# A change to a kernel

A Trainium2 kernel in raw Bass. Each change is traced through the code before it is run; then its result is given, and at the end why.

## The inputs

From the reference program:

~~~python
D_MODEL = 1024
BATCH = 1
SEQ = 256
DEPTH = 2
CHUNK = 64
Q_BLOCK = 128
ROPE_THETA = 500000.0
HEAD_DIM = 64
MLA_HEADS = 8
DIFF_HEADS = 4
FOX_HEADS = 4
D_MIX = (MLA_HEADS + DIFF_HEADS + FOX_HEADS) * HEAD_DIM
MLA_Q_RANK = 384
MLA_KV_RANK = 256
MLA_NOPE = 64
MLA_ROPE = 32
MLA_V = HEAD_DIM
DIFF_QK = HEAD_DIM // 2
DIFF_V = HEAD_DIM
DIFF_ROT = DIFF_QK // 4
DIFF_W = DIFF_HEADS * HEAD_DIM
FOX_W = FOX_HEADS * HEAD_DIM
IN_SPLITS = (MLA_Q_RANK, MLA_KV_RANK, MLA_ROPE,
             DIFF_W, DIFF_W, DIFF_W,
             FOX_W, FOX_W, FOX_W, FOX_HEADS)
IN_COLS = MLA_Q_RANK + MLA_KV_RANK + MLA_ROPE + 3 * DIFF_W + 3 * FOX_W + FOX_HEADS
N_EXPERTS = 16
N_GROUPS = 4
GROUP_SIZE = N_EXPERTS // N_GROUPS
TOP_K = 2
D_EXPERT = 512
DEEPNORM_ALPHA = (2 * DEPTH) ** 0.25
DEEPNORM_BETA = (8 * DEPTH) ** -0.25
LN_EPS = 1e-5
RMS_EPS = 1e-6
NEG_INF = -1e30
F32 = jnp.float32
D_FF = 2816
FFN_RESIDUAL = 0.5
SSD_HEADS = 16
SSD_HEAD_DIM = 64
SSD_GROUPS = 2
WINDOW = 128
def setup_inputs(seed=0):
    out = dict(first_inputs(seed))
    for name, value in second_inputs(seed + 1).items():
        if name != "x":
            out[name + "_2"] = value
    return out
def setup_inputs(seed=0):
    import zlib
    import numpy as np
    out = dict(_drawn_inputs(seed))
    spreads = {}
    factors = {'mla_q_norm_g': 8.0,
     'mla_kv_norm_g': 3.213,
     'diff_lam_k1': 3.323,
     'diff_subln_g': 2.715,
     'mem_norm_2': 7.332,
     'mem_knorm_2': 8.0,
     'ssd_conv_b_2': 3.858,
     'attn_bqkv_2': 4.569,
     'attn_qnorm_2': 7.84,
     'attn_knorm_2': 8.0,
     'attn_sinks_2': 18.825,
     'attn_bo_2': 4.142,
     'xattn_norm_2': 8.0,
     'xattn_qnorm_2': 8.0}
    for name, (base, spread) in spreads.items():
        noise = np.random.default_rng([zlib.crc32(name.encode()), seed]).standard_normal(out[name].shape)
        drawn = base * np.exp(spread * noise) if base else spread * noise
        out[name] = jnp.asarray(drawn.astype(out[name].dtype))
    for name, factor in factors.items():
        out[name] = (out[name] * factor).astype(out[name].dtype)
    return out
~~~

## The kernel

This version passes the check below. Parts that the changes do not touch are left out, as marked.

~~~python
from collections import Counter, namedtuple
from contextlib import ExitStack
import math
import numpy as np
import concourse.bass as bass
from concourse import mybir
F32 = mybir.dt.float32
F32R = mybir.dt.float32r
I32 = mybir.dt.int32
ACT = mybir.ActivationFunctionType
ALU = mybir.AluOpType
AXX = mybir.AxisListType.X
D, T, DEPTH, HD = 1024, 256, 2, 64
# ... lines 14 to 22 left out
IN_COLS = sum(IN_PARTS.values())
# ... lines 24 to 45 left out
    hi = (np.asarray(x, np.float32).view(np.uint32) & 0xFFFFF000).view(np.float32)
# ... lines 47 to 114 left out
        for k0 in range(0, kt, per):
# ... lines 116 to 258 left out
    def tick(self, *keys, sem=None, by=1):
        sem = sem or self.name
        self.n[sem] += by
        for key in keys:
            self.K.at[key] = Mark(sem, self.n[sem])
        return self.K.sem[sem], by
# ... lines 265 to 267 left out
    def need(self, *keys):
        out = []
        for key in keys:
            if key is None or self.dry:
                continue
            if isinstance(key, list):
                out += self.need(*key)
                continue
            sem, value = key if isinstance(key, Mark) else self.K.at[key]
            if value > self.seen.get(sem, 0):
                self.seen[sem] = value
                out.append((self.K.sem[sem], value))
        return out
# ... lines 281 to 293 left out
        after = Counter(c.n)
# ... lines 295 to 337 left out
def mixed(main, side, places):
    at = 0
    for place in places:
        while at < place:
            next(main)
            at += 1
        next(side)
    run(side)
    run(main)
# ... lines 347 to 359 left out
def bc(ap, axis, n):
    ap = ap.unsqueeze(axis)
    shape = list(ap.shape)
    shape[axis] = n
    return ap.broadcast_to(shape)
def r3(ap, b):
    return ap.rearrange("p (a b) -> p a b", b=b)
def even_odd(ap, w):
    return ap.rearrange("p (s b d) -> p b s d", b=2, d=w)
PAIRS = [(0, 1), (2, 3)]
class Kernel:
# ... lines 371 to 375 left out
        self.hi = [sb(f"hi{i}", CW, F32R) for i in range(NR)]
        self.lo = [sb(f"lo{i}", CW, F32R) for i in range(NR)]
        self.thi = sb("thi", 8 * T, F32R)
        self.tlo = sb("tlo", 8 * T, F32R)
# ... lines 380 to 382 left out
        self.gb_ = sb("gb_", 2 * D)
# ... lines 384 to 386 left out
        self.maskr = sb("maskr", 640, F32R)
# ... lines 388 to 390 left out
        self.scr = sb("scr", SCR)
        self.scr_r = nc.alloc_sbuf_tensor_at("scr_r", [128, SCR], F32R, offset=nc.sbuf_base - 4 * SCR)
        self.rw = self.rows[:, row_len("swa") - 128:row_len("swa")]
        self.bank = [ctx.enter_context(nc.psum_tensor(f"bank{i}", [128, 512], F32)) for i in range(8)]
# ... lines 395 to 427 left out
    def room(self, at, n, count=None):
        if count is None:
            return self.scr[:, at:at + n]
        return [self.scr[:, at + i * n:at + (i + 1) * n] for i in range(count)]
# ... lines 432 to 452 left out
                *c.tick(("hi", i, p), sem="hi"))
# ... lines 454 to 464 left out
                *c.tick(("lo", i, p), sem="lo"))
    def pieces(self, c, name, Kd, N, wide=512, part=slice(None)):
        kt = Kd // 128
        for n0, w, k0, n in plan_moving(Kd, N, wide)[part]:
# ... lines 469 to 471 left out
    def rounded(key):
        return tuple({"lo": "hi", "qlo": "qhi"}.get(x, x) for x in key)
    def moving_pe(self, t, c, S, name, Kd, N, ready, free, src=None, turned=False, pairs=PAIRS, wide=512, quarters=None,
                  part=slice(None)):
        thi, tlo = src or (self.thi, self.tlo)
# ... lines 477 to 480 left out
        for n0, w, k0, n in plan:
# ... lines 482 to 533 left out
    def pair_pe(self, t, c, S, name, f, bank, ready, free, turned=False):
        i = c.chunk(name)
        hi, lo = self.hi[i % NR], self.lo[i % NR]
# ... lines 537 to 557 left out
        hi, lo = self.hi[i % NR], self.lo[i % NR]
# ... lines 559 to 571 left out
    def turn_pe(self, t, c, S, tag, src, kts, ready, free, b0=4, strip=None):
        strip = strip or (lambda tt, k: src(tt)[:, k * 128:(k + 1) * 128])
        for n, k0 in enumerate(range(0, kts, 2)):
            kk = min(2, kts - k0)
            bank = self.bank[b0 + n % 4]
            for w in c.need(ready, free[n]):
                t.wait_ge(*w)
            for j in range(kk):
                for tt in range(2):
                    m = t.transpose(bank[:, j * T + tt * 128:j * T + tt * 128 + 128],
                                    strip(tt, k0 + j), self.ident)
            m.then_inc(*c.tick((S, tag, "tp", n)))
    def turn_act(self, a, c, S, tag, kts, scale=None, free=None, hi=None, b0=4, part=slice(None), wrap=4):
        hi = self.thi if hi is None else hi
        for n, k0 in [*enumerate(range(0, kts, 2))][part]:
            kk = min(2, kts - k0)
            bank = self.bank[b0 + n % wrap]
            for w in c.need((S, tag, "tp", n), free):
                a.wait_ge(*w)
            if scale is None:
                a.activation(hi[:, k0 * T:(k0 + kk) * T], bank[:, :kk * T], ACT.Copy).then_inc(
                    *c.tick((S, tag, "hi", n)))
            else:
                for j in range(kk):
                    a.activation(hi[:, (k0 + j) * T:(k0 + j + 1) * T], bank[:, j * T:(j + 1) * T], ACT.Copy,
                                 scale=self.vec(scale, k0 + j)).then_inc(*c.tick((S, tag, "hi", n)))
    def turn_dve(self, v, c, S, tag, kts, scale=None, free=None, hi=None, lo=None, b0=4, part=slice(None), wrap=4):
        hi = self.thi if hi is None else hi
        lo = self.tlo if lo is None else lo
        for n, k0 in [*enumerate(range(0, kts, 2))][part]:
            kk = min(2, kts - k0)
            bank = self.bank[b0 + n % wrap]
            for w in c.need((S, tag, "hi", n), free):
                v.wait_ge(*w)
            if scale is None:
                sl = slice(k0 * T, (k0 + kk) * T)
                v.tensor_tensor(lo[:, sl], bank[:, :kk * T], hi[:, sl].bitcast(F32), ALU.subtract).then_inc(
                    *c.tick((S, tag, "lo", n)))
            else:
                for j in range(kk):
                    sl = slice((k0 + j) * T, (k0 + j + 1) * T)
                    v.scalar_tensor_tensor(lo[:, sl], bank[:, j * T:(j + 1) * T], self.vec(scale, k0 + j),
                                           hi[:, sl].bitcast(F32), ALU.mult, ALU.subtract).then_inc(
                        *c.tick((S, tag, "lo", n)))
    @staticmethod
    def turned(S, tag, kts=8):
# ... lines 618 to 633 left out
        for tt in range(2):
# ... lines 635 to 638 left out
    def ln_scaled(self, v, c, S, src, tts=(0, 1)):
        for tt in tts:
# ... lines 641 to 652 left out
    def ln_turn_pe(self, t, c, S, tag, before, src, free, tts=(0, 1)):
        for tt in tts:
# ... lines 655 to 661 left out
    def rms_act(self, a, c, S, tag, src, groups, width, ready, col, junk):
        for i in range(groups):
            for w in c.need(ready, c.last):
                a.wait_ge(*w)
            a.activation(junk[:, :width], src[:, i * width:(i + 1) * width], ACT.Square,
                         accum_out=self.st[:, col + i:col + i + 1]).then_inc(*c.tick((S, tag, "ss")))
# ... lines 668 to 678 left out
        for tt in range(2):
            self.rms_act(a, c, S, ("n", tt), src[tt], 1, D, ready[tt], 64 + 8 * tt, junk)
    def rms_x_dve(self, v, c, S, src, out):
        for tt in range(2):
# ... lines 683 to 688 left out
        for tt in range(2):
# ... lines 690 to 705 left out
    def heads_act(self, a, c, S, tag, n, width, dst, banks, p0=0, free=None):
        for m, part in enumerate(self.blocks(n)):
            if m % 2 == 0:
# ... lines 709 to 711 left out
                a.activation(dst[p0:p0 + width, i0:i0 + len(part) * 128],
                             self.bank[banks[m % len(banks)]][0:width, :len(part) * 128], ACT.Copy).then_inc(
                    *c.tick((S, tag, "ev", m)))
    def heads_dve(self, v, c, S, tag, n, width, dst, banks, p0=0, free=None):
# ... lines 716 to 733 left out
    def strips_act(self, a, c, S, tag, dst, bank, free=None):
        for w in c.need((S, tag, "tp"), free):
            a.wait_ge(*w)
        a.activation(dst[:, 0:2 * T], self.bank[bank][:, :], ACT.Copy).then_inc(*c.tick((S, tag, "ev")))
    def strips_dve(self, v, c, S, tag, dst, bank, free=None):
        for w in c.need((S, tag, "tp"), free):
            v.wait_ge(*w)
        v.tensor_copy(dst[:, 0:2 * T], self.bank[bank][:, :]).then_inc(*c.tick((S, tag, "ev")))
    @staticmethod
    def parts(n):
# ... lines 744 to 748 left out
        order = []
        interleave([one(u) for u in range(n)], 2)
        return order
    def attention_pe(self, t, c, S, units, ready, free, sc, pt, lean=False, order=None):
        for u, p in order or self.parts(len(units)):
            unit = units[u]
            H, nk = len(unit["heads"]), unit["nk"]
            per, nt, dv = unit.get("per", 512 // nk), nk // 128, unit["dv"]
            if p == 0:
# ... lines 758 to 761 left out
                for j in range(H if "scores" in unit else 0):
                    bank = self.bank[PAIRS[u % 2][j // per]]
                    if "mask" in unit and j % per == 0:
                        hb = min(per, H - j)
                        t.matmul(bank[:, :hb * nk], self.identr, bc(unit["mask"], 1, hb), start=True, stop=False)
                    m = unit["scores"](t, bank[:, (j % per) * nk:(j % per + 1) * nk], unit["heads"][j],
                                       j % per == per - 1 or j == H - 1)
                m.then_inc(*c.tick((S, "scores", u)))
# ... lines 770 to 781 stand in the diff
                    hb = min(hp, H - i * hp)
                    if lean:
                        bank, prior = self.bank[PAIRS[u % 2][i]], None
                    else:
                        bank = self.bank[6 + (u + i) % 2]
                        prior = [(S, "o", u - 1), (S, "o", u - 2) if u > 1 else None] if u else free[3]
                    for w in c.need([(S, "pt", u, n) for n in range(H * nt // 4)], prior):
                        t.wait_ge(*w)
                    for j in range(i * hp, i * hp + hb):
                        for k in range(nt):
                            m = t.matmul(bank[:, (j - i * hp) * dv:(j - i * hp + 1) * dv],
                                         pt[u % 2][:, (j * nt + k) * 128:(j * nt + k + 1) * 128],
# ... lines 794 to 800 stand in the diff
            per, nt, dv, scale = unit.get("per", 512 // nk), nk // 128, unit["dv"], unit["scale"]
            c0 = 96 + 80 * (u % 2)
            m, s, x, b = (self.st[:, c0 + 16 * i:c0 + 16 * i + H] for i in range(4))
            if p == 1:
# ... lines 805 to 812 left out
                if "shift" in unit:
                    v.scalar_tensor_tensor(m, m, scale, unit["shift"], ALU.mult, ALU.add).then_inc(*c.tick())
                    for w in c.need(c.last):
                        v.wait_ge(*w)
                    v.tensor_tensor(b, unit["shift"], m, ALU.subtract).then_inc(*c.tick((S, "bias", u)))
                elif "sink" in unit:
                    v.scalar_tensor_tensor(r3(m, H // 2), r3(m, H // 2), scale, unit["sink"], ALU.mult, ALU.max).then_inc(
                        *c.tick())
                    for w in c.need(c.last):
                        v.wait_ge(*w)
                    v.tensor_tensor(r3(x, H // 2), unit["sink"], r3(m, H // 2), ALU.subtract).then_inc(*c.tick())
# ... lines 824 to 829 stand in the diff
                        v.wait_ge(*w)
                    v.tensor_tensor(s, s, x, ALU.add).then_inc(*c.tick())
                for w in c.need((S, "exp", u), c.last):
                    v.wait_ge(*w)
                v.reciprocal(s, s).then_inc(*c.tick())
                if "lam" in unit:
                    for w in c.need(c.last):
                        v.wait_ge(*w)
                    v.tensor_scalar(s[:, 1:H:2], s[:, 1:H:2], unit["lam"], None, ALU.mult).then_inc(*c.tick())
                for n in range(1, H * nt // 4):
                    for w in c.need((S, "pT", u, n), (S, "o", u - 2) if u > 1 else None):
                        v.wait_ge(*w)
                    v.tensor_copy(pt[u % 2][:, n * 512:(n + 1) * 512], self.bank[4 + n][:, :]).then_inc(
                        *c.tick((S, "pt", u, n)))
            elif p == 4:
                hp = 512 // dv
                for i in range((H + hp - 1) // hp):
# ... lines 847 to 851 left out
                    if "lam" in unit:
# ... lines 853 to 856 left out
                        v.tensor_tensor(r3(unit["out"], dv), o8[:, 0:hb:2, :], o8[:, 1:hb:2, :], ALU.subtract).then_inc(
# ... lines 858 to 861 left out
                    else:
                        v.tensor_tensor(r3(unit["out"], dv)[:, i * hp:i * hp + hb, :], ps, rr, ALU.mult).then_inc(
                            *c.tick((S, "o", u)))
            yield
    def attention_act(self, a, c, S, units, sc, pt, order=None):
        for u, p in order or self.parts(len(units)):
            unit = units[u]
            H, nk, scale = len(unit["heads"]), unit["nk"], unit["scale"]
            per, nt = unit.get("per", 512 // nk), nk // 128
            c0 = 96 + 80 * (u % 2)
            s, x, b = (self.st[:, c0 + 16 * i:c0 + 16 * i + H] for i in (1, 2, 3))
            if p == 2:
                for j in range(H):
                    for w in c.need((S, "bias", u), [(S, "pT", u - 2, n) for n in range(units[u - 2]["nb"])] if u > 1 else None):
# ... lines 876 to 888 stand in the diff
        for kind, f in plan:
            if kind == "gu" and quad:
                self.quad_pe(t, c, S, name, f, ready if f == 0 else None,
                             [(S, "out", f - 4), (S, "out", f - 3)] if f >= 4 else [free4[f, 4 + f], free4[f + 1, 5 + f]]
# ... lines 893 to 924 left out
    def gated_act(self, a, c, S, name, plan, at, gate=False, aside=None, quad=False):
        sil, val = self.room(at, T, 4), self.room(at + 4 * T, T, 4)
        for kind, f in plan:
# ... lines 928 to 931 left out
            for f in self.strips_then(f, quad):
# ... lines 933 to 940 left out
                a.activation(self.ahi[:, sl], val[f % 4], ACT.Copy).then_inc(*c.tick((S, "ahi", f)))
            if aside:
                aside(f)
    def gated_pool(self, g, c, S, plan, at, gate, aside=None):
        sil = self.room(at, T, 4)
        for kind, f in plan:
# ... lines 947 to 952 left out
    def gated_dve(self, v, c, S, name, plan, at, gate=False, aside=None, quad=False):
        sil, val = self.room(at, T, 4), self.room(at + 4 * T, T, 4)
        for kind, f in plan:
# ... lines 956 to 976 left out
    def wide_pe(self, t, c, S, plan, at, ready, free, held, aside=None):
        _, val = self.wide_rooms(at)
        last = max(f for k, f in plan if k == "gu") // 2
# ... lines 980 to 988 left out
        for kind, f in plan:
# ... lines 990 to 1045 left out
    def wide_act(self, a, c, S, plan, at, scaled=True, aside=None):
        sil, _ = self.wide_rooms(at)
        last = max(f for k, f in plan if k == "gu") // 2
# ... lines 1049 to 1053 left out
        for kind, f in plan:
# ... lines 1055 to 1057 left out
            if kind == "gu" and f % 2:
                for tt in range(2):
# ... lines 1060 to 1062 left out
                    a.activation(sil[tt], self.wide_bank(p, tt)[:, 0:T], ACT.Silu,
                                 scale=self.rstd(tt) if scaled else 1.0).then_inc(*c.tick((S, "sil", p, tt)))
# ... lines 1065 to 1070 left out
    def wide_dve(self, v, c, S, plan, at, scaled=True, aside=None):
        sil, val = self.wide_rooms(at)
        last = max(f for k, f in plan if k == "gu") // 2
# ... lines 1074 to 1079 left out
        for kind, f in plan:
# ... lines 1081 to 1099 left out
    def add_dve(self, v, c, S, name, pair_turn, bias=None, split=True):
# ... lines 1101 to 1105 left out
        for tt in range(2):
# ... lines 1107 to 1121 left out
    def half_squares_act(self, a, c, S, before, junk):
        for tt in range(2):
            for half in range(2):
# ... lines 1125 to 1127 left out
                a.activation(junk, self.x(tt)[:, half * 512:half * 512 + 512], ACT.Square, scale=1.0 / 32,
                             accum_out=self.st[:, col:col + 1]).then_inc(*c.tick((S, ("n", tt), "ss")))
# ... lines 1130 to 1141 left out
        for tt in range(2):
# ... lines 1143 to 1151 left out
        for tt in range(2):
# ... lines 1153 to 1173 left out
        for tt in range(2):
# ... lines 1175 to 1181 left out
        for tt in range(2):
# ... lines 1183 to 1195 left out
    def mixer_rooms(self):
        q_at = 2 * IN_COLS
        at = q_at + 4096
        proj = self.room(0, IN_COLS, 2)
        R = {"proj": proj, "q": self.room(q_at, 768, 2),
             "v": self.room(q_at + 3072, 512, 2), "att": self.room(at, 1024, 4),
             "qT": self.room(at + 4096, 8 * T), "kT": self.room(at + 6144, 8 * T),
             "fqT": self.room(at + 8192, 2 * T), "fkT": self.room(at + 9216, 2 * T), "y": self.room(at + 8192, D, 2)}
# ... lines 1204 to 1210 stand in the diff
    @staticmethod
    def col(proj, tt, n):
        return proj[tt][:, IN_AT[n]:IN_AT[n] + IN_PARTS[n]]
    def mixer_units(self, l, S):
        R = self.mixer_rooms()
        qT, kT, fqT, fkT, lb = (R[n] for n in ("qT", "kT", "fqT", "fkT", "lb"))
        col = lambda tt, i: self.col(R["proj"], tt, i)
        cum = [self.st[:, 8:12], self.st[:, 12:16]]
        def unit(tt, heads, out, m, kT_, qT_, place, **kw):
            nk = 128 * (tt + 1)
            two = 2 if "lam" in kw else 1
            h0, ng = heads[0] // two, len(heads) // two
            def score(t, out, h, last):
                p0, p1, at = place(h)
                return t.matmul(out, qT_[p0:p1, at + tt * 128:at + tt * 128 + 128], kT_[p0:p1, at:at + nk],
                                start=False, stop=last)
            def paired(t, c, banks, heads):
                per = 512 // nk
                for j0 in range(0, per, 2):
                    for b in range(2):
                        t.matmul(banks[b][:, j0 * nk:(j0 + 2) * nk], self.identr, bc(self.maskr[:, m + 256 - nk:m + 256], 1, 2),
                                 start=True, stop=False)
                    for w in c.need(c.last) if j0 else ():
                        t.wait_ge(*w)
                    for j in (j0, j0 + 1):
                        for b in range(2):
                            x = score(t, banks[b][:, j * nk:(j + 1) * nk], heads[b * per + j], j == j0 + 1)
                    if j0 + 2 < per:
                        x.then_inc(*c.tick())
                return x
            def forgetting(t, c, banks, heads):
                for b in range(2):
                    out = banks[b][:, 0:2 * nk]
                    t.matmul(out, self.identr, bc(self.maskr[:, m + 256 - nk:m + 256], 1, 2), start=True, stop=False)
                    t.matmul(out, self.ones[0:4, :], r3(lb[b], T)[0:4, :, 0:nk], start=False, stop=False)
                for j in range(2):
                    for b in range(2):
                        x = score(t, banks[b][:, j * nk:(j + 1) * nk], heads[2 * b + j], j == 1)
                return x
            def scores(t, out, h, last):
# ... lines 1251 to 1257 stand in the diff
        for tt, hs in ((0, range(8)), (1, range(4)), (1, range(4, 8))):
            units.append(unit(tt, list(hs), R["o_diff"], 128, kT, qT,
                              lambda h: (32 * (h // 2), 32 * (h // 2) + 32, h % 2 * T), scale=32 ** -0.5, lam=self.lam[:, 2:3],
                              ready=[(S, "dq", "ev"), (S, "dk", "ev")],
                              v=vals(lambda k: col(k, "dv"), hs[0] // 2, 2)))
        for tt in (0, 1):
            units.append(unit(tt, list(range(4)), R["o_fox"], 384, fkT, fqT,
                              lambda h: (64 * (h // 2), 64 * (h // 2) + 64, h % 2 * T), per=2, scale=0.125, shift=cum[tt],
# ... lines 1266 to 1272 stand in the diff
    PLAN = [(0, 0), None, (0, 1), (1, 0), None, (0, 2), (1, 1), None, (0, 3), (1, 2), None, (0, 4), (1, 3), None, (1, 4), None,
            (2, 0), None, (2, 1), (3, 0), None, (2, 2), (3, 1), None,
            (2, 3), None, (3, 2), (2, 4), None, (3, 3), (4, 0), None, (4, 1), None, None, (3, 4), (4, 2), (4, 3), None,
            (4, 4), None, (5, 0), (5, 1), (6, 0), (5, 2), (6, 1), (5, 3), None, (6, 2), (5, 4), (7, 0), None, None, (7, 1),
            (6, 3), None, (7, 2), (6, 4), None, (7, 3), None, None, (7, 4), None, None]
    ORDER, BESIDE = placed(PLAN)
    def diff_squares_act(self, a, c, S, o):
        for tt in range(2):
            self.rms_act(a, c, S, ("dn", tt), o[tt], 4, 64, (S, "o", 2), 80 + 8 * tt, self.gb_[:, 1088:1152])
    def diff_means_dve(self, v, c, S):
        for tt in range(2):
            self.rms_dve(v, c, S, ("dn", tt), 4, 64, 1e-6, 80 + 8 * tt)
    def diff_pow(self, g, c, S):
        for tt in range(2):
            self.rms_pool(g, c, S, ("dn", tt), 4, 80 + 8 * tt)
    def diff_scaled_dve(self, v, c, l, S, o):
        lam_init = 0.8 - 0.6 * math.exp(-0.3 * l)
        for tt in range(2):
# ... lines 1291 to 1293 left out
            v.tensor_tensor(x, x, bc(self.st[:, col + 4:col + 8], 2, 64), ALU.mult).then_inc(*c.tick())
# ... lines 1295 to 1300 left out
        hi, lo = self.hi[i % NR], self.lo[i % NR]
# ... lines 1302 to 1314 left out
    def mixer_pe(self, t, c, l):
        S, (before, ln, src) = f"mix{l}", self.before_mixer(l)
        R = self.mixer_rooms()
        proj, q = R["proj"], R["q"]
        col = lambda tt, i: self.col(proj, tt, i)
        wi_a, wi_b, wi_c, uq, ukv, wo_b, wo_a = (f"{n}{l}" for n in ("wi_a", "wi_b", "wi_c", "uq", "ukv", "wo_b", "wo_a"))
        ev = lambda name, turn: [(S, name, "ev", turn, tt) for tt in range(2)]
# ... lines 1322 to 1330 left out
        def side():
            yield from self.moving_pe(t, c, S, wi_b, D, 1024, x, [[x[3], x[3]]], pairs=two)
            self.strips_pe(t, c, S, "fq", lambda tt: col(tt, "fq"), 6, ev(wi_a, 1), ev(wi_b, 1)[0:1])
            self.strips_pe(t, c, S, "fk", lambda tt: col(tt, "fk"), 7, ev(wi_b, 0), ev(wi_b, 1)[1:2])
            yield
            yield from self.moving_pe(t, c, S, wi_c, D, IN_COLS - 2048, x, [[(S, "fq", "ev"), (S, "fk", "ev")]], pairs=two)
            for w in c.need((S, "lf"), ev(wi_c, 0)):
                t.wait_ge(*w)
            lf = [self.st[:, 0:4], self.st[:, 4:8]]
            t.matmul(self.bank[6][:, 0:4], self.tri, lf[0], start=True, stop=True)
            t.matmul(self.bank[6][:, 4:8], self.ones, lf[0], start=True, stop=False)
            t.matmul(self.bank[6][:, 4:8], self.tri, lf[1], start=False, stop=True).then_inc(*c.tick((S, "cums")))
            t.matmul(self.bank[7][0:4, 0:T], lf[0], self.zto[:, 128:384], start=True, stop=False)
            t.matmul(self.bank[7][0:4, 0:T], lf[1], self.zto[:, 0:T], start=False, stop=True).then_inc(*c.tick((S, "keyed")))
            self.turn_pe(t, c, S, "q", lambda tt: col(tt, "cq"), 3, (S, "lat", 0), [(S, "cum"), (S, "lb")], b0=6)
            yield
            yield from self.moving_pe(t, c, S, uq, 384, 768, self.turned(S, "q", 3), [self.turned(S, "q", 3)],
                                      (self.ahi, self.alo), pairs=two)
            self.turn_pe(t, c, S, "kv", lambda tt: col(tt, "ckv"), 2, (S, "lat", 1), ev(uq, 1), b0=6)
            for w in c.need((S, "kroped"), ev(uq, 1)):
                t.wait_ge(*w)
            for tt in range(2):
                m = t.transpose(self.bank[7][0:32, tt * 128:(tt + 1) * 128], col(tt, "kr"), self.ident)
            m.then_inc(*c.tick((S, "kr", "tp")))
            yield
            kv, keys = self.turned(S, "kv", 2), [(S, "hk", "ev", n) for n in range(6)]
            self.keys_pe(t, c, S, ukv, kv, keys[0:2])
            yield
            yield
            yield
            yield from self.moving_pe(t, c, S, ukv, 256, 512, kv, [[keys[2:4], keys[4:6]]], pairs=two)
            self.heads_pe(t, c, S, "hq", lambda tt, h: q[tt][:, h * 96:(h + 1) * 96], 8, 96, (S, "qroped"), (6, 7), ev(ukv, 0))
            yield
            yield
            self.turn_pe(t, c, S, "ob", None, 4, [(S, "dn", 0), (S, "dn", 1), (S, "o", 4)], self.heads(S, "hq", 8)[2:], b0=6,
                         strip=lambda tt, k: R["o_diff" if k < 2 else "o_fox"][tt][:, k % 2 * 128:k % 2 * 128 + 128])
            yield
            ob = self.turned(S, "ob", 4)
            yield from self.moving_pe(t, c, S, wo_b, 512, D, ob, [ob], (self.thi[:, 4 * T:], self.tlo[:, 4 * T:]), pairs=two, quarters=0)
        mixed(self.attention_pe(t, c, S, self.mixer_units(l, S), None, [ev(wi_a, 0), ev(wi_a, 1),
# ... lines 1371 to 1377 stand in the diff
        self.router_sums_pe(t, c, l)
        next(wo)
        next(wo)
        for tt in range(2):
# ... lines 1382 to 1388 left out
        for tt in range(2):
# ... lines 1390 to 1392 left out
    def mixer_act(self, a, c, l):
        S, (before, ln, src) = f"mix{l}", self.before_mixer(l)
        R = self.mixer_rooms()
        proj, q, qT, kT = (R[n] for n in ("proj", "q", "qT", "kT"))
        wi_a, wi_b, wi_c, uq, ukv, wo_b, wo_a = (f"{n}{l}" for n in ("wi_a", "wi_b", "wi_c", "uq", "ukv", "wo_b", "wo_a"))
# ... lines 1398 to 1400 left out
        for n in range(4):
            for w in c.need((S, "x", "tp", n)):
                a.wait_ge(*w)
            for k in (2 * n, 2 * n + 1):
                a.activation(xT[n // 2][:, k % 4 * T:(k % 4 + 1) * T], self.bank[4 + n][:, k % 2 * T:(k % 2 + 1) * T],
                             ACT.Identity, bias=self.vec(ln + "_b", k), scale=self.vec(ln + "_g", k)).then_inc(*c.tick())
            for w in c.need(c.last):
                a.wait_ge(*w)
            a.activation(self.thi[:, n * 512:(n + 1) * 512], xT[n // 2][:, n % 2 * 512:n % 2 * 512 + 512], ACT.Copy).then_inc(
                *c.tick((S, "x", "hi", n)))
        if l == 0:
            for w in c.need("masks"):
                a.wait_ge(*w)
            a.activation(self.maskr[:, :], self.room(2 * D, 640), ACT.Copy).then_inc(*c.tick())
        def proj_in(name, n_cols, c0):
            for turn, n0, w, full in self.pieces(c, name, D, n_cols):
                self.split_act(a, c)
                if full:
                    for x in c.need((S, name, "mm", turn, 0)):
                        a.wait_ge(*x)
                    a.activation(proj[0][:, c0 + n0:c0 + n0 + w], self.bank[(6 if c0 else PAIRS[turn][0])][:, :w],
                                 ACT.Copy).then_inc(*c.tick((S, name, "ev", turn, 0)))
# ... lines 1423 to 1427 left out
        for i, _ in enumerate(proj_in(wi_a, 1024, 0)):
            if i == 0:
# ... lines 1430 to 1432 left out
                if l == 0:
                    att = R["att"][2]
# ... lines 1435 to 1442 left out
        def side():
# ... lines 1444 to 1454 left out
            a.activation(both, both, ACT.Exp, scale=-1.0).then_inc(*c.tick())
# ... lines 1456 to 1464 left out
            for turn, n0, w, full in self.pieces(c, uq, 384, 768):
                self.split_act(a, c)
                for tt in range(2):
                    for x in c.need((S, uq, "mm", turn, tt)):
                        a.wait_ge(*x)
                    a.activation(q[tt][:, n0:n0 + w], self.bank[6 + tt][:, :w], ACT.Copy).then_inc(*c.tick((S, uq, "ev", turn, tt)))
# ... lines 1471 to 1474 left out
            a.activation(r3(kT, T)[64:96, 0:4, :], bc(self.bank[7][0:32, 0:T], 1, 4), ACT.Copy).then_inc(*c.tick((S, "hk", "ev", 0)))
# ... lines 1476 to 1478 left out
            for b in range(2):
                for w in c.need((S, "hk", "mm", b)):
                    a.wait_ge(*w)
                a.activation(*self.keys_out(kT, b, 0), ACT.Copy).then_inc(*c.tick((S, "hk", "ev", 2 + 2 * b)))
# ... lines 1483 to 1490 left out
            a.activation(R["v"][0], self.bank[6][:, :], ACT.Copy).then_inc(*c.tick((S, ukv, "ev", 0, 0)))
# ... lines 1492 to 1495 left out
            self.turn_act(a, c, S, "ob", 4, hi=self.thi[:, 4 * T:], b0=6)
            yield
            for _ in self.pieces(c, wo_b, 512, D):
                self.split_act(a, c)
                for _ in range(4):
                    yield
# ... lines 1502 to 1508 stand in the diff
        for half in range(2):
            self.router_copy(a, c, l, 2 * half)
        c.end(S)
    def rope(self, v, c, rt, x, H, half, cos, sin, after, *done):
# ... lines 1513 to 1523 left out
        v.tensor_tensor(x4[:, :, 0, :], v4(t1)[:, :, 0, :], v4(t2)[:, :, 1, :], ALU.subtract).then_inc(*c.tick())
        v.tensor_tensor(x4[:, :, 1, :], v4(t1)[:, :, 1, :], v4(t2)[:, :, 0, :], ALU.add).then_inc(*c.tick(*done))
# ... lines 1526 to 1532 left out
        for tt in range(2):
# ... lines 1534 to 1563 left out
    def mixer_dve(self, v, c, l):
        S, (before, ln, src) = f"mix{l}", self.before_mixer(l)
        R = self.mixer_rooms()
        proj, q, vv, qT, kT, y = (R[n] for n in ("proj", "q", "v", "qT", "kT", "y"))
        col = lambda tt, i: self.col(proj, tt, i)
        row = lambda n: self.row("mla", n)
        wi_a, wi_b, wi_c, uq, ukv, wo_b, wo_a = (f"{n}{l}" for n in ("wi_a", "wi_b", "wi_c", "uq", "ukv", "wo_b", "wo_a"))
# ... lines 1571 to 1631 left out
        def side():
# ... lines 1633 to 1661 left out
            for b in range(2):
                v.scalar_tensor_tensor(r3(R["lb"][b], T)[0:4], bc(self.bank[7][0:4, 0:T], 1, 2), -8.0,
                                       bc(self.ident[0:4, 2 * b:2 * b + 2], 2, T), ALU.mult, ALU.mult).then_inc(
# ... lines 1665 to 1677 left out
            v.tensor_copy(r3(kT, T)[64:96, 4:8, :], bc(self.bank[7][0:32, 0:T], 1, 4)).then_inc(*c.tick((S, "hk", "ev", 1)))
# ... lines 1679 to 1685 left out
            for b in range(2):
                for w in c.need((S, "hk", "mm", b)):
                    v.wait_ge(*w)
                v.tensor_copy(*self.keys_out(kT, b, 1)).then_inc(*c.tick((S, "hk", "ev", 3 + 2 * b)))
# ... lines 1690 to 1698 left out
            v.tensor_copy(vv[1], self.bank[7][:, :]).then_inc(*c.tick((S, ukv, "ev", 0, 1)))
# ... lines 1700 to 1705 left out
            for turn, n0, w, full in self.pieces(c, wo_b, 512, D):
# ... lines 1707 to 1709 left out
                for tt in range(2):
                    for x in c.need((S, wo_b, "mm", turn, tt)):
                        v.wait_ge(*x)
# ... lines 1713 to 1722 stand in the diff
                self.split_dve(v, c)
            for tt in range(2):
                for x in c.need((S, wo_a, "mm", turn, tt), (S, wo_b, "ev", turn, tt)):
                    v.wait_ge(*x)
                v.tensor_tensor(y[tt][:, n0:n0 + w], y[tt][:, n0:n0 + w], self.bank[PAIRS[turn][tt]][:, :w],
# ... lines 1728 to 1739 left out
        S = f"mix{l}"
        R = self.mixer_rooms()
# ... lines 1742 to 1748 left out
    def router_gains_dve(self, v, c, l):
        S, R = f"moe{l}", self.moe_rooms(l)
        wr = r3(self.rw, 16)
        for i, gb in enumerate("gb"):
# ... lines 1753 to 1755 left out
            v.tensor_tensor(R["wgb"][:, :, i, :], wr, bc(self.vecs[:, at:at + 8], 2, 16), ALU.mult).then_inc(*c.tick((S, "wgb")))
    def router_sums_pe(self, t, c, l):
        S, R = f"moe{l}", self.moe_rooms(l)
# ... lines 1759 to 1764 left out
        S, R = f"moe{l}", self.moe_rooms(l)
# ... lines 1766 to 1771 left out
        S, M = f"moe{l}", f"mix{l}"
# ... lines 1773 to 1782 left out
        S, R = f"moe{l}", self.moe_rooms(l)
# ... lines 1784 to 1791 left out
        S, R, M = f"moe{l}", self.moe_rooms(l), f"mix{l}"
# ... lines 1793 to 1801 left out
        R = {"es": self.room(0, 2048), "xT": self.room(2048, 8 * T), "mm": self.room(4096, D, 2)}
# ... lines 1803 to 1821 left out
        last = l == DEPTH - 1
# ... lines 1823 to 1826 left out
        S, R = f"moe{l}", self.moe_rooms(l)
# ... lines 1828 to 1838 left out
        S, R = f"moe{l}", self.moe_rooms(l)
# ... lines 1840 to 1842 left out
        for tt in range(2):
# ... lines 1844 to 1870 left out
        S, R = f"moe{l}", self.moe_rooms(l)
# ... lines 1872 to 1895 left out
    def moe_dve(self, v, c, l):
        S, R = f"moe{l}", self.moe_rooms(l)
        sc, bi, t1, t2, t3, g1, g2, g3, g4, oh = (R[n] for n in ("sc", "bi", "t1", "t2", "t3", "g1", "g2", "g3", "g4", "oh"))
# ... lines 1899 to 1917 left out
        for tt in range(2):
# ... lines 1919 to 1941 left out
        for tt in range(2):
# ... lines 1943 to 1987 left out
        for tt in range(2) if l == DEPTH - 1 else (1,):
# ... lines 1989 to 2008 left out
        S, R = f"moe{l}", self.moe_rooms(l)
# ... lines 2010 to 2020 left out
        S, R = f"moe{l}", self.moe_rooms(l)
        sc, bi, t1, t2, t3, oh = (R[n] for n in ("sc", "bi", "t1", "t2", "t3", "oh"))
# ... lines 2023 to 2051 left out
        S, R = f"moe{l}", self.moe_rooms(l)
# ... lines 2053 to 2055 left out
        for tt in range(2):
# ... lines 2057 to 2069 left out
        free = [(V, "out", f) for f in range(NE * FE // 128 - 4, NE * FE // 128)]
# ... lines 2071 to 2076 left out
        S, R = f"moe{l}", self.moe_rooms(l)
# ... lines 2078 to 2083 left out
        S, R = f"moe{l}", self.moe_rooms(l)
# ... lines 2085 to 2097 left out
        for tt in range(2):
# ... lines 2099 to 2113 left out
        S, R = f"moe{l}", self.moe_rooms(l)
# ... lines 2115 to 2124 left out
        S, R = f"moe{l}", self.moe_rooms(l)
# ... lines 2126 to 2156 left out
        for kind, f in plan_experts():
# ... lines 2158 to 2215 left out
        free = [(V, "val", 30), (V, "val", 31), (V, "alo", 30), (V, "alo", 31)]
# ... lines 2217 to 2240 left out
        S, R = f"moe{l}", self.moe_rooms(l)
# ... lines 2242 to 2258 left out
        for kind, f in plan_experts():
# ... lines 2260 to 2285 left out
        S, R = f"moe{l}", self.moe_rooms(l)
# ... lines 2287 to 2320 left out
        for kind, f in plan_experts():
# ... lines 2322 to 2353 left out
        for tt in range(2):
# ... lines 2355 to 2384 left out
        ev = [(S, w, "ev", b // 2, b % 2) for b in range(4)]
        return ev + (self.turned(S, "o") if S == "ssd" else [(S, "pt", 1, 0), (S, "pt", 1, 1)] + self.turned(S, "o")[2:])
    def ffn_pe(self, t, c, S):
        gain, before = self.FFN[S]
        free = self.freed(before)
# ... lines 2390 to 2404 left out
        gain, before = self.FFN[S]
# ... lines 2406 to 2422 left out
        gain, before = self.FFN[S]
# ... lines 2424 to 2440 left out
        for tt in range(2):
# ... lines 2442 to 2471 left out
        S, before, wq, wo = f"cross{l}", ("ssd", "swa")[l], f"xwq{l}", f"xwo{l}"
        q, qT, P, pt = self.cross_rooms()
        free = self.freed(before)
# ... lines 2475 to 2713 left out
    SWA_ORDER, SWA_BESIDE = placed(SWA_PLAN)
# ... lines 2715 to 2736 left out
        def side():
            yield from wq2
            yield
            yield
            self.turn_pe(t, c, S, "q1", lambda tt: qkv[tt][:, 1024:1536], 4, qn("q1"), ev("wq2", 0), b0=6)
            yield
            self.turn_pe(t, c, S, "o1", lambda tt: o[tt], 4, [(S, "o", 1), (S, "o", 2)], q1, b0=6)
            yield
            yield from self.moving_pe(t, c, S, "wo_1", 512, D, o1, [o1], pairs=two, quarters=0)
# ... lines 2746 to 2777 left out
        def side():
            for _ in wq2:
                for _ in range(4):
                    yield
            squares("q1", "wq2")
            yield
            yield
            self.turn_act(a, c, S, "q1", 4, hi=R["qh"][:, 4 * T:], b0=6)
            yield
            self.turn_act(a, c, S, "o1", 4, b0=6)
            yield
            for _ in dense("wo_1", 512, D):
                for _ in range(4):
                    yield
# ... lines 2792 to 2874 left out
        def side():
            yield from wq2
            means("q1")
            yield
            scaled("q1")
            yield
            self.turn_dve(v, c, S, "q1", 4, hi=R["qh"][:, 4 * T:], lo=R["ql"][:, 4 * T:], b0=6)
            yield
            self.turn_dve(v, c, S, "o1", 4, b0=6)
            yield
            yield from dense_out("wo_1", [(6, 7)], self.row("swa", "bo"), quarters=True)
# ... lines 2886 to 2913 left out
    def ssd_pe(self, t, c):
# ... lines 2915 to 2923 left out
        U = [(S, "U", f) for f in (2, 3, 4, 5)]
# ... lines 2925 to 3503 left out
~~~

## The check

Each version is built for the chip and then run in the instruction-level simulator with its race detector on. The run must end, and the outputs must be finite and agree with the reference within bounds. A version can fail by a data race, a semaphore race, a deadlock, NaN or inf, wrong values, a read of memory that it has not written, or a refusal by the build. The simulator fills memory that was never written with NaN and refuses most reads of bytes that still belong to an earlier tile. The race detector takes semaphore waits and drains, with what follows from them, as order. Queue order serves between TensorE's matmuls and transposes, except in the row-tile case below; on another engine it does not order a compute instruction's write after an earlier compute instruction's read, whatever the distance. It also counts as data races, when nothing orders them, two engines on one PSUM bank and 32-partition quadrant, reads included; two matmuls from different row tiles of one tiling mode into one bank and quadrant; and two Pool instructions in which different Q7 cores both read or both write the same 16 partitions, the cores being counted from each operand's start partition. A wait on an engine's compute instruction covers its earlier compute instructions. Most reads of SBUF or PSUM bytes last written under another tensor's name are refused, padding included.

## Change 1, to the kernel above

~~~diff
--- before.py
+++ after.py
@@ -770,12 +770,23 @@
             elif p == 3:
                 for n in range(H * nt // 4):
                     prior = [(S, "pt", w, n) for w in range(u) if units[w]["nb"] > n][-1:]
-                    for w in c.need((S, "exp", u), prior or free[2]):
+                    for w in c.need((S, "prob", u, n) if "turned" in unit else (S, "exp", u), prior or free[2]):
                         t.wait_ge(*w)
                     for q in range(4):
                         at = (4 * n + q) * 128
                         m = t.transpose(self.bank[4 + n][:, q * 128:(q + 1) * 128], sc[u % 2][:, at:at + 128], self.ident)
                     m.then_inc(*c.tick((S, "pT", u, n)))
+            elif p == 4 and "turned" in unit:
+                bank = self.bank[PAIRS[u % 2][0]]
+                for i in range(H // 2):
+                    for w in c.need([(S, "pt", u, n) for n in range(2 * (i + 1) * nt // 4)]):
+                        t.wait_ge(*w)
+                    for k in range(nt):
+                        for j in (2 * i, 2 * i + 1):
+                            m = t.matmul(bank[j % 2 * 64:j % 2 * 64 + 64, i * 128:(i + 1) * 128], unit["v"](j, k),
+                                         pt[u % 2][:, (j * nt + k) * 128:(j * nt + k + 1) * 128],
+                                         start=(k == 0), stop=(k == nt - 1))
+                m.then_inc(*c.tick((S, "pv", u)))
             elif p == 4:
                 hp = 512 // dv
                 for i in range((H + hp - 1) // hp):
@@ -794,7 +805,7 @@
                                          unit["v"](j, k), start=(k == 0), stop=(k == nt - 1))
                     m.then_inc(*c.tick((S, "pv", u, i)))
             yield
-    def attention_dve(self, v, c, S, units, pt, st2=None, lean=False, order=None):
+    def attention_dve(self, v, c, S, units, pt, st2=None, lean=False, order=None, sc=None):
         for u, p in order or self.parts(len(units)):
             unit = units[u]
             H, nk = len(unit["heads"]), unit["nk"]
@@ -824,6 +835,27 @@
                     v.tensor_scalar(b, m, -1.0, None, ALU.mult).then_inc(*c.tick((S, "bias", u)))
                 else:
                     v.tensor_scalar(b, m, -scale, None, ALU.mult).then_inc(*c.tick((S, "bias", u)))
+            elif p == 3 and "turned" in unit:
+                hn = H // 2
+                for n in range(2):
+                    sn = s[:, n * hn:(n + 1) * hn]
+                    for w in c.need((S, "exp", u, n)):
+                        v.wait_ge(*w)
+                    v.reciprocal(sn, sn).then_inc(*c.tick())
+                    for w in c.need(c.last):
+                        v.wait_ge(*w)
+                    x = r3(sc[u % 2][:, n * 512:(n + 1) * 512], nk)
+                    v.tensor_tensor(x, x, bc(sn, 2, nk), ALU.mult).then_inc(*c.tick((S, "prob", u, n)))
+                for w in c.need((S, "pT", u, 1), (S, "o", u - 2)):
+                    v.wait_ge(*w)
+                v.tensor_copy(pt[u % 2][:, 512:1024], self.bank[5][:, :]).then_inc(*c.tick((S, "pt", u, 1)))
+            elif p == 4 and "turned" in unit:
+                hi, lo, k0, tt0, done = unit["turned"]
+                hi, lo = (r3(x, T)[:, k0:k0 + H // 2, tt0:tt0 + 128] for x in (hi, lo))
+                for w in c.need((S, "ohi", u)):
+                    v.wait_ge(*w)
+                v.tensor_tensor(lo, r3(self.bank[PAIRS[u % 2][0]][:, :H * 64], 128), hi.bitcast(F32), ALU.subtract).then_inc(
+                    *c.tick((S, "o", u), done))
             elif p == 3:
                 if "sink" in unit:
                     for w in c.need((S, "expx", u)):
@@ -876,13 +908,19 @@
                         a.wait_ge(*w)
                     ps = self.bank[PAIRS[u % 2][j // per]][:, (j % per) * nk:(j % per + 1) * nk]
                     a.activation(sc[u % 2][:, j * nk:(j + 1) * nk], ps, ACT.Exp, bias=b[:, j:j + 1], scale=scale,
-                                 accum_out=s[:, j:j + 1]).then_inc(*c.tick((S, "exp", u)))
+                                 accum_out=s[:, j:j + 1]).then_inc(*c.tick((S, "exp", u), (S, "exp", u, 2 * j // H)))
                 if "sink" in unit:
                     a.activation(x, x, ACT.Exp).then_inc(*c.tick((S, "expx", u)))
             elif p == 3:
                 for w in c.need((S, "pT", u, 0), (S, "o", u - 2) if u > 1 else None):
                     a.wait_ge(*w)
                 a.activation(pt[u % 2][:, 0:512], self.bank[4][:, :], ACT.Copy).then_inc(*c.tick((S, "pt", u, 0)))
+            elif p == 4 and "turned" in unit:
+                hi, lo, k0, tt0, done = unit["turned"]
+                for w in c.need((S, "pv", u)):
+                    a.wait_ge(*w)
+                a.activation(r3(hi, T)[:, k0:k0 + H // 2, tt0:tt0 + 128], r3(self.bank[PAIRS[u % 2][0]][:, :H * 64], 128),
+                             ACT.Copy).then_inc(*c.tick((S, "ohi", u), self.rounded(done)))
             yield
     def gated_pe(self, t, c, S, name, plan, ready, turned, free4, free0, aside=None, quad=False):
         nf = max(f for k, f in plan if k == "gu") + 1
@@ -1204,7 +1242,6 @@
         R["rt"] = [R["att"][1][:, 0:512], R["att"][1][:, 512:1024]]
         R["rt_late"] = [self.gb_[:, 1664:1920], self.room(at + 10240, 256)]
         R["lb"] = [proj[tt][:, 0:512] for tt in range(2)]
-        R["o_mla"] = self.room(q_at, 512, 2)
         R["o_diff"] = [self.gb_[:, 1152 + 256 * tt:1408 + 256 * tt] for tt in range(2)]
         R["o_fox"] = [self.col(proj, tt, "fq") for tt in range(2)]
         return R
@@ -1251,7 +1288,7 @@
                 return score(t, out, h, last)
             kind = {"banked": paired} if "lam" in kw else {"banked": forgetting} if "shift" in kw else {"scores": scores}
             return dict(tt=tt, heads=heads, nk=nk, nb=len(heads) * (tt + 1) // 4, dv=64,
-                        **kind, mask=self.maskr[:, m + 256 - nk:m + 256], out=out[tt][:, h0 * 64:(h0 + ng) * 64], **kw)
+                        **kind, mask=self.maskr[:, m + 256 - nk:m + 256], out=out and out[tt][:, h0 * 64:(h0 + ng) * 64], **kw)
         def vals(src, h0, two=1):
             return lambda j, k: src(k)[:, (h0 + j // two) * 64:(h0 + j // two + 1) * 64]
         units = []
@@ -1266,7 +1303,8 @@
                               ready=[(S, "fq", "ev"), (S, "fk", "ev"), (S, "cum"), (S, "lb")],
                               v=vals(lambda k: col(k, "fv"), 0)))
         for tt, hs in ((0, range(8)), (1, range(4)), (1, range(4, 8))):
-            units.append(unit(tt, list(hs), R["o_mla"], 128, kT, qT, lambda h: (0, 96, h * T), scale=96 ** -0.5,
+            units.append(unit(tt, list(hs), None, 128, kT, qT, lambda h: (0, 96, h * T), scale=96 ** -0.5,
+                              turned=(self.thi[:, :4 * T], self.tlo[:, :4 * T], hs[0] // 2, tt * 128, (S, "oa", "lo", hs[0] // 4)),
                               ready=[self.heads(S, "hq", 8), *[(S, "hk", "ev", n) for n in range(6)]],
                               v=vals(lambda k: R["v"][k], hs[0])))
         return units
@@ -1371,7 +1409,6 @@
                                                                                 [(S, "dq", "ev"), (S, "dk", "ev")]],
                                 R["att"][0:2], R["att"][2:4], lean=True, order=self.ORDER), side(), self.BESIDE)
         c.end((S, "att"))
-        self.turn_pe(t, c, S, "oa", lambda tt: R["o_mla"][tt], 4, (S, "o", 7), ev(wo_b, 1), b0=6)
         wo = self.moving_pe(t, c, S, wo_a, 512, D, self.turned(S, "oa", 4), [[(S, "o", 6)] * 2, [(S, "o", 7)] * 2], turned=True,
                             quarters=512)
         next(wo)
@@ -1502,7 +1539,6 @@
         mixed(self.attention_act(a, c, S, self.mixer_units(l, S), R["att"][0:2], R["att"][2:4], order=self.ORDER), side(),
               self.BESIDE)
         c.end((S, "att"))
-        self.turn_act(a, c, S, "oa", 4, b0=6)
         for _ in self.pieces(c, wo_a, 512, D):
             self.split_act(a, c)
         y = R["y"]
@@ -1713,10 +1749,9 @@
                     v.scalar_tensor_tensor(y[tt][:, n0:n0 + w], self.x(tt)[:, n0:n0 + w], ALPHA, self.bank[6 + tt][:, :w],
                                            ALU.mult, ALU.add).then_inc(*c.tick((S, wo_b, "ev", turn, tt)))
                 yield
-        mixed(self.attention_dve(v, c, S, self.mixer_units(l, S), R["att"][2:4], self.gb_, lean=True, order=self.ORDER),
-              side(), self.BESIDE)
+        mixed(self.attention_dve(v, c, S, self.mixer_units(l, S), R["att"][2:4], self.gb_, lean=True, order=self.ORDER,
+                                 sc=R["att"][0:2]), side(), self.BESIDE)
         c.end((S, "att"))
-        self.turn_dve(v, c, S, "oa", 4, b0=6)
         self.router_gains_dve(v, c, l)
         for turn, n0, w, full in self.pieces(c, wo_a, 512, D):
             if turn == 0:
~~~

### Trace

1. The hunks in order.
 - `attention_pe`: p 3 waits on `("prob", u, n)` for turned units. A new p 4 writes `bank[PAIRS[u % 2][0]]`, reads `pt[u % 2]`, and ticks `("pv", u)`.
 - `attention_dve`: takes `sc`. New p 3 scales `sc` in place and copies bank 5 to `pt[..., 512:1024]`. New p 4 writes `lo` from the pv bank and ticks `("o", u)` and `done`.
 - `attention_act`: the exp tick gets a half key. New p 4 writes `hi`, ticks `("ohi", u)` and the rounded key.
 - `mixer_rooms` and `unit`: `o_mla` goes and `out` may be None.
 - Units 5, 6, 7 get `turned=(thi, tlo, k0, tt0, done)`.
 - The `oa` calls of `turn_pe`, `turn_act` and `turn_dve` go. `sc` is passed to the DVE.

2. Unit shapes. Unit 5 is tt=0, H=8, nk=128, nt=1. Units 6 and 7 are tt=1, H=4, nk=256, nt=2. In each, H·nk = 1024 and H·nt = 8, so two groups of 512 columns. For H=8 the key `2 * j // H` gives 0 for j=0..3 and 1 for j=4..7; for H=4 it gives 0,0,1,1. Half n therefore covers `sc` columns n·512 to n·512+511, which are the columns transposed by group n.

3. DVE p 3. Is the in-place scaling ordered? It waits `("exp", u, n)`, takes the reciprocal, waits `c.last`, multiplies, and ticks `prob`. The PE transposes wait for that tick. The next exp into the same `sc` slot and `s` columns waits `("pT", u - 2, n)`, which lies behind `prob`. The broadcast of `sn` is [128, H/2, nk], the shape of `x`. Closed.

4. Is there a cycle at p 3? The DVE emits both `prob` ticks before it waits for `("pT", u, 1)`, and the PE group n needs only `prob` n and an older `pt`. Both engines follow the same ORDER, and exp belongs to the earlier part. No cycle appears.

5. PE p 4 shapes. Stationary `unit["v"](j, k)` is [128, 64] and moving `pt` is [128, 128], so the output is [64, 128], at partitions 0 or 64. Even and odd heads use different quadrants. For nt=2 the order is k=0 even, k=0 odd, k=1 even, k=1 odd. The Trainium skill's page on PSUM puts a starting matmul's cleared bits at the bank times the quadrants it writes, so the odd start leaves the even sum's bits alone. The next i starts after both k of the previous i, and cleared bits leave data intact. The accumulation holds.

6. PE p 4 waits, run by hand. The line is `c.need([(S, "pt", u, n) for n in range(2 * (i + 1) * nt // 4)])`.
 - Unit 6 or 7, nt=2: i=0 gives 4 // 4 = 1, so `pt` 0 is awaited; j=0,1 with k=0,1 reads blocks 0..3, columns 0..511. i=1 gives 8 // 4 = 2, so `pt` 1 is awaited for blocks 4..7. Correct.
 - Unit 5, nt=1: i=0 gives 2 // 4 = 0, so nothing is awaited, while j=0,1 reads columns 0..255 of `pt[1]`.
 - i=1 gives 4 // 4 = 1, so `pt` 0 is awaited, for columns 256..511.
 - i=2 gives 6 // 4 = 1, so only `pt` 0 is awaited, while j=4,5 reads columns 512..767, which the DVE copy writes under `("pt", 5, 1)`.
 - i=3 gives 8 // 4 = 2 and both are awaited, too late for i=2.

7. Can another wait on the PE queue cover these reads? The writers are the ACT copy `pt[u % 2][:, 0:512]` and the DVE copy of bank 5, both in slot (5, 3), after the PE's own transposes. PLAN has (5, 3), None, (6, 2), (5, 4). Part 2 shows no branch in the printed PE code, so only the one side step can carry a wait. Counting Nones puts it seventeenth of 25, near `turn_pe` for `"ob"` or the beginning of `wo_b`. The `ob` waits are `dn`, `("o", 4)` and the `hq` heads; `("o", 4)` is from slot (4, 4), before (5, 3), and none names `pt` of unit 5. A `wo_b` step waits for `ob` turned and for weight splits. Whether some of those marks fall after both copies depends on left-out lines (`placed`, the split helpers). To close everything, both an ACT mark and a DVE mark issued after the copies would be required. The printed code supplies neither.

8. Could the ACT wait at i=1 cover the DVE copy? The ACT copy waits for `("pT", 5, 0)` and `("o", 3)`, both older than the DVE's `pt` 1 copy. It does not. Issue order on the PE queue says nothing of another engine's write either.

9. Remaining places. Key `(oa, lo, 0)` is ticked by units 5 and 6 and `(oa, lo, 1)` by unit 7. Unit 5's blocks 2,3 precede unit 7's on the DVE queue, and a wait on the latter covers them. The destination of unit 7 is blocks 2,3 of `thi`, disjoint from `ob` at `4 * T` upward. `kv` occupies `thi[:, :2 * T]`; the ACT write to `hi` waits `("pv", u)`, which covers the earlier PE matmuls over `ukv`. DVE `lo` waits `ohi`, which orders the two readers of the pv bank. Both PSUM reads have a single PSUM input, and the outputs are SBUF.

10. Weighing. Layout, accumulation, bank sharing and the keys hold. Unit 5's floor division leaves the i=0 matmuls unordered with the ACT write of `pt[1][:, 0:512]`, and the i=2 matmuls unordered with the DVE write of columns 512..1023. The second needs only the missing DVE wait to be flagged. Stale probabilities might follow, but the detector should report the unordered read first. The forecast is a data race on `pt` in the first mixer's unit 5.

Verdict before the run: it fails with a data race (chance of passing: 10 in 100).

### Result

The version failed with a data race.

~~~text
RaceCondition: Single-core race (core 0)
READ(scr) without proper synchronization with prior op WRITE(scr) which is Activation instruction #119, but this READ is only synchronized with Activation instructions through #118.
Prior Instruction I-30002 : ACT Activation wait:S[s_pe]>=53 out=[dt.float32@scr_set+11592:[[19240, 128], [1, 512]]] in=[dt.float32@bank4_set:[[512, 128], [1, 512]], 0, 1, 0] func=ActivationFunctionType.Copy  update:S[s_act]++1
Current Instruction I-3217 :  PE Matmult out=[dt.float32@bank2_set:[[512, 64], [1, 128]]] in=[dt.float32@scr_set+11592:[[19240, 128], [1, 128]], dt.float32@scr_set+7496:[[19240, 128], [1, 64]]] start_tensor_calc=True stop_tensor_calc=True tile_size=(128, 64) tile_position=(0, 0) 
~~~

## Trying a fix

Step 6 found it: I-3217 writes bank2 and reads `scr` at 11592, the start of `pt[1]`, unordered with Activation #119, the bank4 copy. `2 * (i + 1) * nt // 4` rounds down for nt = 1. A repair can round up, which also mends i = 2.

~~~diff
--- before.py
+++ after.py
@@ -780,5 +780,5 @@
                 bank = self.bank[PAIRS[u % 2][0]]
                 for i in range(H // 2):
-                    for w in c.need([(S, "pt", u, n) for n in range(2 * (i + 1) * nt // 4)]):
+                    for w in c.need([(S, "pt", u, n) for n in range((2 * (i + 1) * nt + 3) // 4)]):
                         t.wait_ge(*w)
                     for k in range(nt):
~~~

For nt = 1 the counts become 1, 1, 2, 2, and for nt = 2 they stay 1, 2, so every block read is waited for. Both copies precede slot (5, 4) on their queues and need nothing from it, so no cycle is added. The remaining risk is a second fault behind the first, in the new `hi` and `lo` writes or in left-out lines that define `turned` and bank reuse. Chance of passing: 85 in 100.

The patched version passed the check.

The run confirms that rounding up closes the reported race and that the check finds no fault behind it; the patched version was not run on a chip. It does not show separately that the i=2 wait was needed. The patch cures the fault without excess order: i=0 and i=1 of unit 5 can still start before `pt` 1, and units 6 and 7 keep their waits. It gives up no part of the change.

## Why change 1 failed

The deciding rule is that a read must be ordered after the write by another engine. The Trainium skill's architecture page says that engines run in parallel and synchronize only through semaphores, and calls unsynced access to the same memory a real hazard. A chip could thus multiply stale or half-written probabilities (not run). Before the change these units took the older `p == 4` branch, whose `range(H * nt // 4)` awaits both groups before any matmul.

The trace in hindsight. The forecast of the trace was right, and step 6 decided it. Step 7 left open whether the side step's left-out lines cover the copies; the message settles this for the ACT copy, which the PE's waits had not reached. Step 7 is too strict where it requires both an ACT mark and a DVE mark: since what follows from waits counts as order, one mark issued after one copy, by an engine that had itself waited for the other copy, would serve for both. The DVE half of the doubt, the i=2 read of columns 512..767, is not settled by the message; the failing code has no printed wait for it, and the patched version awaits both groups there.

To carry over. When one wait formula serves units of different shapes, tabulate for each nt and each trip the groups awaited against the columns the matmuls read; a floor division that is exact for nt=2 can fall one group short for nt=1.
